# Re-spacing the S5 state steps and splitting the gate and output DMA round trips into finer pieces

A Trainium2 kernel in raw Bass, reviewed for correctness before it was run.

## The reference

~~~python
import math, functools
import jax, jax.numpy as jnp
from jax import lax
import numpy as np
D_MODEL = 1024
BATCH = 1
SEQ = 2048
DEPTH = 1
DEC_BATCH = 8
DEC_SEQ = 16
PAST_LEN = 512
CHUNK = 64
HEAD_DIM = 64
N_FOX_HEADS = 8
FOX_WIDTH = N_FOX_HEADS * HEAD_DIM
SSM_CH_PER_GROUP = 16
SSM_GROUPS = 16
SSM_WIDTH = SSM_GROUPS * SSM_CH_PER_GROUP
SSM_STATE = 64
N_MEM_HEADS = 4
MEM_WIDTH = N_MEM_HEADS * HEAD_DIM
N_MEM = 256
MIX_WIDTH = FOX_WIDTH + SSM_WIDTH + MEM_WIDTH
Q_BLOCK = 128
EPS = 1e-6
IN_SIZES = (FOX_WIDTH, FOX_WIDTH, FOX_WIDTH, FOX_WIDTH, N_FOX_HEADS, SSM_WIDTH, SSM_WIDTH, MEM_WIDTH, MEM_WIDTH)
IN_COLS = 4 * FOX_WIDTH + N_FOX_HEADS + 2 * SSM_WIDTH + 2 * MEM_WIDTH
kernel_name = "hybrid_fox_s5_memory_stream_step"
def rms_norm(x, g):
    xf = x.astype(jnp.float32)
    y = xf * lax.rsqrt(jnp.mean(xf * xf, axis=-1, keepdims=True) + EPS)
    return (y * g.astype(jnp.float32)).astype(x.dtype)
def split_columns(z):
    offs = []
    o = 0
    for s in IN_SIZES[:-1]:
        o += s
        offs.append(o)
    return jnp.split(z, offs, axis=-1)
def fox_block(q, k, v, cq, ck, q_pos, k_pos):
    s = jnp.einsum('bqhd,bkhd->bhqk', q, k).astype(jnp.float32) * (HEAD_DIM ** -0.5)
    s = s + jnp.swapaxes(cq, 1, 2)[..., :, None] - jnp.swapaxes(ck, 1, 2)[..., None, :]
    mask = k_pos[None, :] <= q_pos[:, None]
    p = jax.nn.softmax(jnp.where(mask, s, -jnp.inf), axis=-1)
    return jnp.einsum('bhqk,bkhd->bqhd', p.astype(v.dtype), v)
def fox_attention_prompt(q, k, v, logf):
    B, T, H, Dh = q.shape
    nb = T // Q_BLOCK
    c = jnp.cumsum(logf, axis=1)
    qb = jnp.swapaxes(q.reshape(B, nb, Q_BLOCK, H, Dh), 0, 1)
    cb = jnp.swapaxes(c.reshape(B, nb, Q_BLOCK, H), 0, 1)
    pos = jnp.arange(T)
    pb = pos.reshape(nb, Q_BLOCK)
    out = lax.map(lambda a: fox_block(a[0], k, v, a[1], c, a[2], pos), (qb, cb, pb))
    return jnp.swapaxes(out, 0, 1).reshape(B, T, H, Dh)
def fox_attention_sample(q, k, v, logf, cache_k, cache_v, cache_logf):
    P = cache_k.shape[1]
    T = q.shape[1]
    k_all = jnp.concatenate([cache_k.astype(k.dtype), k], axis=1)
    v_all = jnp.concatenate([cache_v.astype(v.dtype), v], axis=1)
    c_all = jnp.cumsum(jnp.concatenate([cache_logf.astype(jnp.float32), logf], axis=1), axis=1)
    return fox_block(q, k_all, v_all, c_all[:, P:], c_all, P + jnp.arange(T), jnp.arange(P + T))
def _complex_affine_combine(e1, e2):
    a1r, a1i, b1r, b1i = e1
    a2r, a2i, b2r, b2i = e2
    ar = a2r * a1r - a2i * a1i
    ai = a2r * a1i + a2i * a1r
    br = a2r * b1r - a2i * b1i + b2r
    bi = a2r * b1i + a2i * b1r + b2i
    return (ar, ai, br, bi)
def s5_mixer(u, h0_re, h0_im, a_re, a_im, log_dt, b_re, b_im, c_re, c_im, d, w_glu, b_glu):
    f32 = jnp.float32
    B, T, _ = u.shape
    uf = u.astype(f32).reshape(B, T, SSM_GROUPS, SSM_CH_PER_GROUP)
    dt = jnp.exp(log_dt.astype(f32))[:, None]
    ar, ai = a_re.astype(f32), a_im.astype(f32)
    mag = jnp.exp(dt * ar)
    abar_re = mag * jnp.cos(dt * ai)
    abar_im = mag * jnp.sin(dt * ai)
    den = ar * ar + ai * ai
    zr = ((abar_re - 1.0) * ar + abar_im * ai) / den
    zi = (abar_im * ar - (abar_re - 1.0) * ai) / den
    br, bi = b_re.astype(f32), b_im.astype(f32)
    bbar_re = zr[..., None] * br - zi[..., None] * bi
    bbar_im = zr[..., None] * bi + zi[..., None] * br
    bu_re = jnp.einsum('btgp,gnp->btgn', uf, bbar_re)
    bu_im = jnp.einsum('btgp,gnp->btgn', uf, bbar_im)
    a_seq_re = jnp.broadcast_to(abar_re, bu_re.shape)
    a_seq_im = jnp.broadcast_to(abar_im, bu_im.shape)
    acum_re, acum_im, h_re, h_im = lax.associative_scan(
        _complex_affine_combine, (a_seq_re, a_seq_im, bu_re, bu_im), axis=1)
    h0r = h0_re.astype(f32)[:, None]
    h0i = h0_im.astype(f32)[:, None]
    h_re = h_re + acum_re * h0r - acum_im * h0i
    h_im = h_im + acum_re * h0i + acum_im * h0r
    y = (jnp.einsum('gpn,btgn->btgp', c_re.astype(f32), h_re)
         - jnp.einsum('gpn,btgn->btgp', c_im.astype(f32), h_im)
         + d.astype(f32) * uf).reshape(B, T, SSM_WIDTH)
    g = jax.nn.gelu(y)
    out = g * jax.nn.sigmoid(g @ w_glu.astype(f32) + b_glu.astype(f32))
    return out.astype(u.dtype), h_re[:, -1], h_im[:, -1]
def memory_attention(q, mk, mv):
    s = jnp.einsum('bqhd,bkhd->bhqk', q, mk.astype(q.dtype)).astype(jnp.float32) * (HEAD_DIM ** -0.5)
    p = jax.nn.softmax(s, axis=-1)
    return jnp.einsum('bhqk,bkhd->bqhd', p.astype(q.dtype), mv.astype(q.dtype))
def memory_kv(mem, mem_norm, w_mem_kv, mem_k_norm):
    B, M, _ = mem.shape
    kv = rms_norm(mem, mem_norm) @ w_mem_kv
    mk, mv = jnp.split(kv, 2, axis=-1)
    mk = rms_norm(mk.reshape(B, M, N_MEM_HEADS, HEAD_DIM), mem_k_norm)
    return mk, mv.reshape(B, M, N_MEM_HEADS, HEAD_DIM)
def mixer_layer(x, w, fox_attend, h0_re, h0_im, mem_k, mem_v):
    (norm_g, w_in, b_forget, fox_q_norm, fox_k_norm, a_re, a_im, log_dt, b_re, b_im,
     c_re, c_im, d, w_glu, b_glu, mem_q_norm, w_out) = w
    B, T, _ = x.shape
    h = rms_norm(x, norm_g)
    fq, fk, fv, fg, ff, su, sg, mq, mg = split_columns(h @ w_in)
    fq = rms_norm(fq.reshape(B, T, N_FOX_HEADS, HEAD_DIM), fox_q_norm)
    fk = rms_norm(fk.reshape(B, T, N_FOX_HEADS, HEAD_DIM), fox_k_norm)
    fv = fv.reshape(B, T, N_FOX_HEADS, HEAD_DIM)
    logf = jax.nn.log_sigmoid(ff.astype(jnp.float32) + b_forget.astype(jnp.float32))
    fox_out = fox_attend(fq, fk, fv, logf).reshape(B, T, FOX_WIDTH) * jax.nn.silu(fg)
    ssm_y, h_re, h_im = s5_mixer(su, h0_re, h0_im, a_re, a_im, log_dt, b_re, b_im, c_re, c_im, d, w_glu, b_glu)
    ssm_out = ssm_y * jax.nn.silu(sg)
    mq = rms_norm(mq.reshape(B, T, N_MEM_HEADS, HEAD_DIM), mem_q_norm)
    mem_out = memory_attention(mq, mem_k, mem_v).reshape(B, T, MEM_WIDTH) * jax.nn.silu(mg)
    mix = jnp.concatenate([fox_out, ssm_out, mem_out], axis=-1) @ w_out
    return x + mix, fk, fv, logf, h_re, h_im
def setup_inputs(seed: int = 0) -> dict:
    key = jax.random.key(seed)
    ks = jax.random.split(key, 40)
    f32 = jnp.float32
    def nrm(k, shape, scale):
        return scale * jax.random.normal(k, shape, f32)
    inp = {}
    inp["x_prompt"] = nrm(ks[0], (BATCH, SEQ, D_MODEL), 1.0)
    inp["x_sample"] = nrm(ks[1], (DEC_BATCH, DEC_SEQ, D_MODEL), 1.0)
    inp["mem_prompt"] = nrm(ks[2], (BATCH, N_MEM, D_MODEL), 1.0)
    inp["cache_fox_k"] = nrm(ks[3], (DEPTH, DEC_BATCH, PAST_LEN, N_FOX_HEADS, HEAD_DIM), 1.0)
    inp["cache_fox_v"] = nrm(ks[4], (DEPTH, DEC_BATCH, PAST_LEN, N_FOX_HEADS, HEAD_DIM), 1.0)
    inp["cache_fox_logf"] = jax.nn.log_sigmoid(3.0 + nrm(ks[5], (DEPTH, DEC_BATCH, PAST_LEN, N_FOX_HEADS), 1.0))
    inp["state_ssm_re"] = nrm(ks[6], (DEPTH, DEC_BATCH, SSM_GROUPS, SSM_STATE), 0.5)
    inp["state_ssm_im"] = nrm(ks[7], (DEPTH, DEC_BATCH, SSM_GROUPS, SSM_STATE), 0.5)
    inp["cache_mem_k"] = nrm(ks[8], (DEPTH, DEC_BATCH, N_MEM, N_MEM_HEADS, HEAD_DIM), 1.0)
    inp["cache_mem_v"] = nrm(ks[9], (DEPTH, DEC_BATCH, N_MEM, N_MEM_HEADS, HEAD_DIM), 1.0)
    inp["norm_g"] = 1.0 + nrm(ks[10], (DEPTH, D_MODEL), 0.02)
    inp["w_in"] = nrm(ks[11], (DEPTH, D_MODEL, IN_COLS), D_MODEL ** -0.5)
    inp["b_forget"] = jnp.linspace(1.0, 6.0, N_FOX_HEADS, dtype=f32)[None, :] + nrm(ks[12], (DEPTH, N_FOX_HEADS), 0.1)
    inp["fox_q_norm"] = 1.0 + nrm(ks[13], (DEPTH, HEAD_DIM), 0.02)
    inp["fox_k_norm"] = 1.0 + nrm(ks[14], (DEPTH, HEAD_DIM), 0.02)
    inp["ssm_a_re"] = -0.5 + nrm(ks[15], (DEPTH, SSM_GROUPS, SSM_STATE), 0.01)
    inp["ssm_a_im"] = (math.pi * jnp.arange(SSM_STATE, dtype=f32))[None, None, :] + nrm(ks[16], (DEPTH, SSM_GROUPS, SSM_STATE), 0.01)
    inp["ssm_log_dt"] = jax.random.uniform(ks[17], (DEPTH, SSM_GROUPS), f32, math.log(1e-3), math.log(1e-1))
    inp["ssm_b_re"] = nrm(ks[18], (DEPTH, SSM_GROUPS, SSM_STATE, SSM_CH_PER_GROUP), (2 * SSM_CH_PER_GROUP) ** -0.5)
    inp["ssm_b_im"] = nrm(ks[19], (DEPTH, SSM_GROUPS, SSM_STATE, SSM_CH_PER_GROUP), (2 * SSM_CH_PER_GROUP) ** -0.5)
    inp["ssm_c_re"] = nrm(ks[20], (DEPTH, SSM_GROUPS, SSM_CH_PER_GROUP, SSM_STATE), SSM_STATE ** -0.5)
    inp["ssm_c_im"] = nrm(ks[21], (DEPTH, SSM_GROUPS, SSM_CH_PER_GROUP, SSM_STATE), SSM_STATE ** -0.5)
    inp["ssm_d"] = nrm(ks[22], (DEPTH, SSM_GROUPS, SSM_CH_PER_GROUP), 0.5)
    inp["w_glu"] = nrm(ks[23], (DEPTH, SSM_WIDTH, SSM_WIDTH), SSM_WIDTH ** -0.5)
    inp["b_glu"] = nrm(ks[24], (DEPTH, SSM_WIDTH), 0.01)
    inp["mem_norm"] = 1.0 + nrm(ks[25], (DEPTH, D_MODEL), 0.02)
    inp["w_mem_kv"] = nrm(ks[26], (DEPTH, D_MODEL, 2 * MEM_WIDTH), D_MODEL ** -0.5)
    inp["mem_q_norm"] = 1.0 + nrm(ks[27], (DEPTH, HEAD_DIM), 0.02)
    inp["mem_k_norm"] = 1.0 + nrm(ks[28], (DEPTH, HEAD_DIM), 0.02)
    inp["w_out"] = nrm(ks[29], (DEPTH, MIX_WIDTH, D_MODEL), MIX_WIDTH ** -0.5)
    return inp
def reference(x_prompt, x_sample, mem_prompt, cache_fox_k, cache_fox_v, cache_fox_logf,
              state_ssm_re, state_ssm_im, cache_mem_k, cache_mem_v,
              norm_g, w_in, b_forget, fox_q_norm, fox_k_norm, ssm_a_re, ssm_a_im, ssm_log_dt,
              ssm_b_re, ssm_b_im, ssm_c_re, ssm_c_im, ssm_d, w_glu, b_glu,
              mem_norm, w_mem_kv, mem_q_norm, mem_k_norm, w_out):
    xp, xs = x_prompt, x_sample
    pk, pv, pf, pre, pim, pmk, pmv = [], [], [], [], [], [], []
    sk, sv, sf, sre, sim = [], [], [], [], []
    for l in range(DEPTH):
        w = (norm_g[l], w_in[l], b_forget[l], fox_q_norm[l], fox_k_norm[l], ssm_a_re[l], ssm_a_im[l],
             ssm_log_dt[l], ssm_b_re[l], ssm_b_im[l], ssm_c_re[l], ssm_c_im[l], ssm_d[l], w_glu[l], b_glu[l],
             mem_q_norm[l], w_out[l])
        mk, mv = memory_kv(mem_prompt, mem_norm[l], w_mem_kv[l], mem_k_norm[l])
        h0 = jnp.zeros((xp.shape[0], SSM_GROUPS, SSM_STATE), jnp.float32)
        xp, k, v, lf, hr, hi = mixer_layer(xp, w, fox_attention_prompt, h0, h0, mk, mv)
        pk.append(k); pv.append(v); pf.append(lf); pre.append(hr); pim.append(hi)
        pmk.append(mk); pmv.append(mv)
        fox_sample = functools.partial(fox_attention_sample, cache_k=cache_fox_k[l],
                                       cache_v=cache_fox_v[l], cache_logf=cache_fox_logf[l])
        xs, k, v, lf, hr, hi = mixer_layer(xs, w, fox_sample, state_ssm_re[l], state_ssm_im[l],
                                           cache_mem_k[l], cache_mem_v[l])
        sk.append(k); sv.append(v); sf.append(lf); sre.append(hr); sim.append(hi)
    y_prompt, y_sample = xp, xs
    fox_k_prompt, fox_v_prompt, fox_logf_prompt = jnp.stack(pk), jnp.stack(pv), jnp.stack(pf)
    ssm_re_prompt, ssm_im_prompt = jnp.stack(pre), jnp.stack(pim)
    mem_k_prompt, mem_v_prompt = jnp.stack(pmk), jnp.stack(pmv)
    fox_k_sample, fox_v_sample, fox_logf_sample = jnp.stack(sk), jnp.stack(sv), jnp.stack(sf)
    ssm_re_sample, ssm_im_sample = jnp.stack(sre), jnp.stack(sim)
    return (y_prompt, y_sample, fox_k_prompt, fox_v_prompt, fox_logf_prompt, ssm_re_prompt, ssm_im_prompt,
            mem_k_prompt, mem_v_prompt, fox_k_sample, fox_v_sample, fox_logf_sample, ssm_re_sample, ssm_im_sample)
_drawn_inputs = setup_inputs
def setup_inputs(seed=0):
    import zlib
    import numpy as np
    out = dict(_drawn_inputs(seed))
    spreads = {}
    factors = {'cache_fox_logf': 4.755,
     'norm_g': 2.862,
     'fox_q_norm': 8.0,
     'fox_k_norm': 2.923,
     'ssm_a_re': 16.203,
     'w_glu': 3.486,
     'b_glu': 64.0,
     'mem_norm': 2.776,
     'mem_q_norm': 8.0,
     'mem_k_norm': 2.693}
    for name, (base, spread) in spreads.items():
        noise = np.random.default_rng([zlib.crc32(name.encode()), seed]).standard_normal(out[name].shape)
        drawn = base * np.exp(spread * noise) if base else spread * noise
        out[name] = __import__('jax').numpy.asarray(drawn.astype(out[name].dtype))
    for name, factor in factors.items():
        out[name] = (out[name] * factor).astype(out[name].dtype)
    return out
~~~

## The kernel before

This version passed the check below.

Parts that the change does not touch are left out, as marked.

~~~python
from contextlib import ExitStack
import numpy as np
import concourse.bass as bass
from concourse import mybir
P = 128
D_MODEL = 1024
KC = D_MODEL // P
SEQ = 2048
DEC_BATCH = 8
DEC_SEQ = 16
TOKENS = SEQ + DEC_BATCH * DEC_SEQ
TILES = TOKENS // P
PROMPT_TILES = SEQ // P
PAST = 512
HD = 64
FOX_HEADS = 8
FOX = FOX_HEADS * HD
GROUPS = 16
CH = 16
SSM = GROUPS * CH
STATE = 64
MEM_HEADS = 4
MEM = MEM_HEADS * HD
N_MEM = 256
EPS = 1e-6
MASKED = -1e30
C_FQ, C_FK, C_FV, C_FG = 0, FOX, 2 * FOX, 3 * FOX
C_FF = 4 * FOX
C_SU = C_FF + FOX_HEADS
C_SG = C_SU + SSM
C_MQ = C_SG + SSM
C_MG = C_MQ + MEM
C_END = C_MG + MEM
# ... lines 34 to 36 left out
ALU = mybir.AluOpType
ACT = mybir.ActivationFunctionType
AX = mybir.AxisListType
class Place:
# ... lines 41 to 47 left out
    def sb(self, name, shape, dt=F32):
        return self.stack.enter_context(self.nc.sbuf_tensor(f"{self.prefix}_{name}", shape, dt))
    def ps(self, name, shape, dt=F32):
        return self.stack.enter_context(self.nc.psum_tensor(f"{self.prefix}_{name}", shape, dt))
    def sem(self, name):
        self.sems.append(self.nc.alloc_semaphore(name=f"{self.prefix}_{name}"))
# ... lines 54 to 56 left out
PASSES = ("state", "keys", "values", "queries", "memkv", "memq", "gate")
COLUMNS = {"state": ((C_FF, FOX_HEADS + 2 * SSM),), "keys": ((C_FK, FOX),), "values": ((C_FV, FOX),),
           "queries": ((C_FQ, FOX),), "memq": ((C_MQ, 2 * MEM),), "gate": ((C_FG, FOX),), "memkv": ((0, 2 * MEM),)}
HEADS = {"keys": FOX_HEADS, "queries": FOX_HEADS, "memq": MEM_HEADS, "memkv": MEM_HEADS}
ROOM = 26624
CONSTS = 8
GATED = {"state": SSM, "memq": MEM, "gate": FOX}
WIDE = 512 + FOX_HEADS
MEM_TILE = TILES
PARTS = ((0, 3), (3, 6), (6, 8))
SPLIT = ("keys", "queries", "memkv", "memq")
LOADED = 7
# ... lines 69 to 140 left out
LEVELS = (SEQ // 16).bit_length() - 1
PREP_TAIL = 1 + 4 + 6 + 2 + 12 + 12
SCAN = [(True, k) for k in range(LEVELS)] + [(False, k) for k in range(LEVELS - 2, -1, -1)]
def state_steps():
# ... lines 145 to 155 left out
    at = 0
    for g in range(GROUPS // 2):
        main.put(at + g, "s5_wbt", g)
        main.put(at + g + 1, "s5_wbt_read", g)
    main.put(3, "s5_bounce", 0)
    main.put(5, "s5_bounce", 1)
    main.put(7, "s5_bounce", 2)
    main.put(5, "s5_turn_start")
    main.put(6, "s5_start_read")
    at += GROUPS // 2 + 2
    for n in range(4):
        main.put(at + 2 + 2 * n, "s5_u", n)
    for n in range(4):
        main.put(at + 8 + 2 * n, "s5_toep_zero", n)
    for g in range(GROUPS // 2):
        main.put(at + 2 * g, "s5_kern", g)
        main.put(at + 2 * g + 1, "s5_kern_read", 2 * g)
        main.put(at + 2 * g + 1, "s5_kern_read", 2 * g + 1)
    at += GROUPS + 1
    main.put(at, "s5_skip")
    main.put(at, "s5_wglu")
    for n in range(4):
        main.put(at + 1 + n, "s5_toep", n)
    at += 6
    for g in range(GROUPS // 2):
        main.put(at + g, "s5_drive", g)
        main.put(at + g + 1, "s5_drive_read", g)
    at += GROUPS // 2 + 1
    main.put(at, "s5_start")
    at += 1
    for up, k in SCAN:
        for half in range(2):
            main.put(at, "s5_scan", up, k, half)
            at += 1
    main.put(at, "s5_ends")
    main.put(at + 2, "s5_turn_ends")
    main.put(at + 4, "s5_ends_read")
    main.put(at + 5, "s5_store_ends")
    at += 5
    for g in range(GROUPS // 2):
        main.put(at + 2 * g, "s5_y", g)
        main.put(at + 2 * g + 1, "s5_y_read", 2 * g)
        main.put(at + 2 * g + 1, "s5_y_read", 2 * g + 1)
    for k in range(4):
        s = at + 4 * k + 6
        main.put(s, "s5_square", k)
        main.put(s + 1, "s5_poly", k, 0)
        main.put(s + 2, "s5_poly", k, 1)
        main.put(s + 3, "s5_tanh", k)
        main.put(s + 4, "s5_gelu", k)
    at += GROUPS + 8
    for n in range(4):
        main.put(at + 2 * n, "s5_y_out", n)
    main.put(at + 12, "s5_y_in", 0)
    main.put(at + 14, "s5_y_in", 1)
    main.put(at + 8, "s5_y_out", 4)
    at += 22
    for n in range(16):
        main.put(at + 3 * n // 4, "s5_glu", n)
        main.put(at + 3 * n // 4 + 1, "s5_glu_tanh", n)
        main.put(at + 3 * n // 4 + 2, "s5_gated", n)
    main.put(at + 8, "s5_store", 0)
    main.put(at + 14, "s5_store", 1)
    return prep.listed(), main.listed()
def decay_steps(s):
    s.put(0, "decay_in")
    s.put(0, "decay_abs")
    s.put(1, "decay_exp")
    s.put(2, "decay_ln")
    s.put(3, "decay_logf")
    s.put(4, "decay_logf_out")
    s.put(4, "decay_prefix", 0)
    s.put(5, "decay_prefix", 1)
    s.put(5, "decay_turn_cache")
    s.put(6, "decay_cache_read")
    s.put(7, "decay_sums")
    s.put(8, "decay_rows_in")
    s.put(8, "decay_high")
    s.put(9, "decay_low")
    s.put(10, "decay_turn")
# ... lines 236 to 238 left out
def sample_steps(s, start):
    PERIOD = 9
# ... lines 241 to 268 left out
ROW_C = HD
def before_attention(nc, K, D, I, O):
    items, visits = projection_visits()
    NV = len(visits)
# ... lines 273 to 313 left out
    NX = sum(1 for p, _, _ in items if p == "state")
# ... lines 315 to 345 left out
    L = 16
    PAIRS = GROUPS // 2
    NB = SEQ // L
    NBS = NB + DEC_BATCH
    J = TOKENS // 8
    NS = PAIRS * DEC_BATCH
# ... lines 352 to 354 left out
    ROUND = 12582912.0
    RE, IM = 0, 1
    CHUNK = GROUPS // 4 * J
    C = FOX_HEADS
    NG = TILES * C
    NSC = DEC_BATCH * C
    T = DEC_SEQ
    KT = PAST // P
    HP, MP = FOX_HEADS // 2, MEM_HEADS // 2
    MROWS = MEM_HEADS * T
    KEYS = PAST + T
    TILE = 2 * T
    with ExitStack() as stack:
# ... lines 368 to 382 left out
        th, z = a.sb("th", [P, MEM]), a.sb("z", [P, MEM])
        ssq, var, rstd, half = (a.sb(k, [P, TILES + 2]) for k in ("ssq", "var", "rstd", "half"))
        hs, hv, hr = (a.sb(k, [P, FOX_HEADS]) for k in ("hs", "hv", "hr"))
        gains = a.sb("gains", [P, 2, KC])
# ... lines 387 to 410 left out
        r.at = 17152 + 4352
        K_su, K_sg = r.take(2, 8, J, at=su_at), r.take(2, 8, J, at=sg_at)
        u = r.take(GROUPS, J, at=su_at)
        toep = r.take(GROUPS, L * CH, at=sg_at)
        ca = r.take(2, PAIRS, L + 1, CH, at=ca_at)
        final = r.take(2, J, 8, at=ca_at)
        wbt = r.take(PAIRS, 2, 2, P, at=wbt_at)
        gt = r.take(2, J, at=wbt_at)
        wb = r.take(2, PAIRS, L, CH, at=scan_at)
        kern = r.take(GROUPS, L * CH, rows=CH, at=scan_at)
        scan, before = r.take(2, PAIRS, NBS, at=scan_at), r.take(2, PAIRS, NBS, at=scan_at + 2 * PAIRS * NBS)
        sg_back = r.take(2, 8, J, at=scan_at)
        t1, t2 = r.take(CHUNK), r.take(CHUNK)
        prm = r.take(3, PAIRS)
        are, aim, log_dt = (prm[:, k, :] for k in range(3))
        dt, decay, theta, turns, ang, ang2, mag, cos, sin, den, rden, am1, zr, zi, x1, x2 = (
            r.take(PAIRS) for _ in range(16))
        braw = r.take(2, PAIRS, CH)
        craw_at = r.at
        craw = r.take(2, 2, 2, STATE)
        bbar_at, ct_at = r.at, r.at + 2 * PAIRS * CH
        bbar, ct = r.take(2, PAIRS, CH), r.take(2, PAIRS, CH)
        pw, pw_rev, lvl = r.take(2, L + 1, PAIRS), r.take(2, L, PAIRS), r.take(2, LEVELS, PAIRS)
        skip = r.take(GROUPS, CH, rows=CH)
        hraw, h0 = r.take(2, P, rows=NS), r.take(2, DEC_BATCH, PAIRS)
        end_p, end_s = r.take(2, PAIRS), r.take(2, NS)
        out_p, out_s = r.take(2, P, rows=PAIRS, at=bbar_at), r.take(2, P, rows=NS, at=ct_at)
        wglu, bglu, bhalf = r.take(2, SSM, at=craw_at), r.take(2), r.take(2)
        assert r.at <= ROOM, r.at
        (s_load, s_exp, s_prm, s_trig, s_wb, s_wbt, s_mats, s_ct, s_bc, s_kern, s_kread, s_kdone, s_toep, s_uin, s_h0,
         s_drive, s_dread, s_before, s_y, s_yread, s_ysq, s_poly, s_ytanh, s_gelu, s_yt, s_glu, s_gtanh, s_final, s_ends,
         s_eread, s_stored, s_dve, s_bounce, s_yout, s_aload, s_bload, s_cload, s_zeroed, s_sg, s_start, s_ctread, s_wglu) = (a.sem("s5" + k) for k in (
             "load exp prm trig wb wbt mats ct bc kern kread kdone toep uin h0 drive dread before y yread sq poly "
             "tanh gelu yt glu gtanh final ends eread stored dve bounce yout aload bload cload zeroed sg start ctread wglu").split())
        NA, NB_LOADS, NC_LOADS, NLOAD = 2 + 2, 2 + 1, 4, 1 + 2
        S5_STORES = 2 * (1 + 1) + 2
        r = Room(late_room)
        tri, ones = r.take(P), r.take(P)
        dexp, dabs, lf = r.take(NG), r.take(NG), r.take(NG)
        prefix = r.take(2, C, PROMPT_TILES)
        dparts, dturned = r.take(2, P), r.take(2, P)
        cache = r.take(KT, DEC_BATCH, C)
        srows, ssum, sones = r.take(KEYS, rows=NSC), r.take(KEYS, rows=NSC), r.take(KEYS, rows=NSC)
        (s_cache, s_abs, s_e, s_ln, s_lf, s_dstored, s_dback, s_t, s_rows, s_ones, s_prefix, s_dsum, s_sum, s_dhi, s_parts,
         s_dturn, s_dturned, s_decay) = (a.sem("d" + k) for k in (
             "cache abs exp ln logf stored back turned rows ones prefix total sum hi parts turn out decay").split())
        qn_s, kn_s, mqn_s = r.take(FOX), r.take(FOX), r.take(MEM)
        qt, knt, mqt = r.take(HP, P), r.take(HP, P), r.take(MP, P)
        qblk, mqblk = r.take(HP, TILE), r.take(MP, TILE)
        kc, vc, mk, mv = r.take(KT, FOX), r.take(KT, FOX), r.take(N_MEM // P, MEM), r.take(N_MEM // P, MEM)
        vn, dec = r.take(FOX), r.take(KEYS)
        kt, mkt = r.take(HP, PAST), r.take(MP, N_MEM)
        sel = r.take(FOX_HEADS, T)
        top, negmax, dens, rdens, mneg, mden, mrden = (r.take(2) for _ in range(7))
        probs, mprobs = r.take(KEYS), r.take(N_MEM)
        pt, ptn, mpt = r.take(KT, P), r.take(P), r.take(2, MROWS)
        out, mout = r.take(P), r.take(P, rows=MROWS)
        assert r.at <= ROOM - 4 * SEQ, r.at
# ... lines 469 to 484 left out
        def _(sp):
            for what, *n in order:
# ... lines 487 to 503 left out
                if what == "parameters":
                    with nc.allow_non_contiguous_dma(reason="parameters: a thousand words each"):
# ... lines 506 to 523 left out
                        elif n[0] == 11:
                            sp.dma_start(skip.rearrange("q g p -> q (g p)"),
                                         I["ssm_d"][0].rearrange("g p -> (g p)").partition_broadcast(CH)).then_inc(s_load, 16)
                        else:
                            k = n[0] - 12
# ... lines 529 to 594 left out
                if what == "s5_bounce":
                    sp.wait_ge(s_tev, turns_upto(pass_start["keys"] - 1))
                    c = n[0]
                    if c < 2:
                        sp.dma_start(D.ssm_in[:, c * P:(c + 1) * P, :].rearrange("s p j -> p s j"), K_su[:, c, :, :])\
                            .then_inc(s_bounce, 16)
                    else:
                        sp.dma_start(D.sg, K_sg[:, :, :, :]).then_inc(s_sg, 16)
                if what == "s5_u":
                    sp.wait_ge(s_bounce, 32)
                    for s in (2 * n[0], 2 * n[0] + 1):
                        sp.dma_start(u[s * CH:(s + 1) * CH, :, :], D.ssm_in[s, :, :].rearrange("(g q) j -> q g j", q=CH))\
                            .then_inc(s_uin, 16)
                if what == "s5_wglu":
                    sp.wait_ge(s_ctread, 2)
                    for c in range(2):
                        sp.dma_start(wglu[:, c, :], I["w_glu"][0, c * P:(c + 1) * P, :]).then_inc(s_wglu, 16)
                if what == "s5_toep":
                    sp.wait_ge(s_kdone, 1)
                    sp.wait_ge(s_zeroed, 4)
                    for s in (2 * n[0], 2 * n[0] + 1):
                        sp.dma_start(toep[s * CH:(s + 1) * CH, :, s * CH:], kern[:, :, 0:(L - s) * CH]).then_inc(s_toep, 16)
                if what == "s5_store_ends":
                    sp.wait_ge(s_eread, 4)
                    for k, (po, so) in enumerate((("ssm_re_prompt", "ssm_re_sample"), ("ssm_im_prompt", "ssm_im_sample"))):
                        sp.dma_start(O[po][0, 0].rearrange("(g r) n -> g (r n)", r=2), out_p[:, k, :]).then_inc(s_stored, 16)
                        sp.dma_start(O[so][0].rearrange("b (g r) n -> (b g) (r n)", r=2), out_s[:, k, :]).then_inc(s_stored, 16)
                if what == "s5_y_out" and n[0] < 4:
                    sp.wait_ge(s_gelu, 4)
                    for s in (2 * n[0], 2 * n[0] + 1):
                        sp.dma_start(D.ssm_out[s, :, :].rearrange("(g q) j -> q g j", q=CH), u[s * CH:(s + 1) * CH, :, :])\
                            .then_inc(s_yout, 16)
                if what == "s5_y_out" and n[0] == 4:
                    sp.wait_ge(s_y, GROUPS)
                    sp.wait_ge(s_sg, 16)
                    sp.dma_start(sg_back[:, :, :, :], D.sg).then_inc(s_yt, 16)
                if what == "s5_y_in":
                    c = n[0]
                    sp.wait_ge(s_yout, 16 * 8)
                    sp.dma_start(K_su[:, c, :, :], D.ssm_out[:, c * P:(c + 1) * P, :].rearrange("s p j -> p s j"))\
                        .then_inc(s_yt, 16)
                if what == "s5_store":
                    m = n[0]
                    sp.wait_ge(s_final, 8 * (m + 1))
                    sp.dma_start(D.ssm[m * P:(m + 1) * P, :], final[:, m, :, :].rearrange("p j s -> p (j s)"))\
                        .then_inc(s_stored, 16)
                if what == "decay_in":
                    s5_done(sp)
                    for k in range(KT):
                        sp.dma_start(cache[:, k, :, :], D.cache_logf[:, k * P:(k + 1) * P, :].rearrange("b p h -> p b h"))\
                            .then_inc(s_cache, 16)
                if what == "decay_logf_out":
                    sp.wait_ge(s_lf, 1)
                    sp.dma_start(D.o_logf_s, lf[:, PROMPT_TILES * C:NG]).then_inc(s_dback, 16)
                    sp.dma_start(D.o_logf.rearrange("(t p) h -> p t h", p=P),
                                 lf[:, 0:PROMPT_TILES * C].rearrange("p (t h) -> p t h", h=C)).then_inc(s_dstored, 16)
                if what == "decay_rows_in":
                    sp.wait_ge(s_dback, 16)
                    for b in range(DEC_BATCH):
                        sp.dma_start(srows[b * C:(b + 1) * C, PAST:],
                                     D.o_logf_s[b * DEC_SEQ:(b + 1) * DEC_SEQ, :].rearrange("t h -> h t"),
                                     allow_slow_non_contiguous=True).then_inc(s_dback, 16)
                if what == "decay_out":
# ... lines 658 to 708 left out
        def _(pe):
            X = nc.tensor
            for what, *n in order:
# ... lines 712 to 813 left out
                if what == "s5_kern":
# ... lines 815 to 821 left out
                    for c in (RE, IM):
                        for r in range(2):
                            rows_g = slice(r * STATE, (r + 1) * STATE)
                            last = X.matmul(b_ps[(2 * g + r) % 3][0:CH, 0:L * CH], bbar[rows_g, c, g, :],
                                            ca[rows_g, c, g, 0:L, :].rearrange("p t q -> p (t q)"),
                                            start=c == RE, stop=c == IM)
# ... lines 828 to 851 left out
                if what == "s5_y":
# ... lines 853 to 855 left out
                        pe.wait_ge(s_eread, 4)
                    if g >= 1:
                        pe.wait_ge(s_yread, 2 * g)
                    for r in range(2):
                        halves = u[:, 2 * g + r, :].rearrange("p (c b) -> p b c", b=2)
                        for b in range(2):
                            for k in range(b + 1):
                                X.matmul(b_ps[(2 * g + r) % 3][:, b * NBS:(b + 1) * NBS],
                                         toep[:, 2 * g + r, (b - k) * P:(b - k + 1) * P], halves[:, k, :],
                                         start=b == 0, stop=False)
                    for b in range(2):
                        for c in (RE, IM):
                            for r in range(2):
                                rows_g = slice(r * STATE, (r + 1) * STATE)
                                last = X.matmul(b_ps[(2 * g + r) % 3][:, b * NBS:(b + 1) * NBS],
                                                ca[rows_g, c, g, 1 + 8 * b:9 + 8 * b, :].rearrange("p t q -> p (t q)"),
                                                before[rows_g, c, g, :], start=False, stop=b == 1 and c == IM)
                                if b == 1 and c == IM:
                                    last.then_inc(s_y, 1)
                if what == "s5_glu":
                    i = n[0]
                    m, s = i // 8, i % 8
                    if i == 0:
                        pe.wait_ge(s_yt, 16 * 3)
                        pe.wait_ge(s_wglu, 32)
                        pe.wait_ge(s_yread, GROUPS)
                    if i >= 2:
                        pe.wait_ge(s_gtanh, i - 1)
                    for c in range(2):
                        last = X.matmul(b_ps[i % 2][:, 0:J], wglu[:, c, m * P:(m + 1) * P], K_su[:, c, s, :],
                                        start=c == 0, stop=c == 1)
                    last.then_inc(s_glu, 1)
                if what == "decay_turn_cache":
                    pe.wait_ge(s_cache, 16 * KT)
                    pe.wait_ge(s_gtanh, 16)
                    for k in range(KT):
                        last = X.transpose(b_ps[2][0:NSC, k * P:(k + 1) * P],
                                           cache[:, k, :, :].rearrange("p b h -> p (b h)"), K.ident[:, :])
                    last.then_inc(s_t, 1)
                if what == "decay_sums":
                    pe.wait_ge(s_prefix, 1)
                    pe.wait_ge(s_ones, 5)
                    by_h = lf[:, 0:PROMPT_TILES * C].rearrange("p (t h) -> p h t", h=C)
                    X.matmul(b_ps[0][:, 0:P], tri, by_h, start=True, stop=False)
                    X.matmul(b_ps[0][:, 0:P], ones, prefix[:, 1, :, :], start=False, stop=True).then_inc(s_dsum, 1)
                if what == "decay_turn":
                    pe.wait_ge(s_parts, 1)
# ... lines 903 to 929 left out
                if what == "smp_scores":
# ... lines 931 to 940 left out
                    else:
                        pe.wait_ge(s_tev, turns_upto(pass_start["memkv"] - 1))
                    pairs = [(h, slice(h * TILE, (h + 1) * TILE)) for h in range(HP)]
                    sel_h, rep_h = sel.rearrange("p h t -> p (h t)"), rep[:, :, :].rearrange("p h t -> p (h t)")
                    for h, rows in pairs:
# ... lines 946 to 972 left out
                if what == "smp_values":
# ... lines 974 to 976 left out
                    pe.wait_ge(s_pread2, b + 1)
                    pairs = [(slice(h * TILE, (h + 1) * TILE), slice(h * P, (h + 1) * P)) for h in range(HP)]
                    for k in range(KT):
                        for rows, cols in pairs:
# ... lines 981 to 989 left out
        def _(act):
            F = nc.scalar.activation
            act.dma_start(gains[:, 0, :], I["norm_g"][0].rearrange("(c p) -> p c", p=P), allow_slow_non_contiguous=True)\
                .then_inc(s_norm, 16)
            for what, *n in order:
# ... lines 995 to 1033 left out
                if what == "first":
# ... lines 1035 to 1046 left out
                    if p in GATED:
# ... lines 1048 to 1054 left out
                        F(sq if p == "gate" else th[:, :], src[:, at:at + m], ACT.Tanh,
                          scale=half[:, t:t + 1]).then_inc(s_th, 1)
                    if p in ("values", "memkv"):
                        act.wait_ge(s_out[v % 2], 16 * stored_upto(v - 1, v % 2))
# ... lines 1059 to 1063 left out
                if what == "turn":
# ... lines 1065 to 1073 left out
                    if p == "state":
                        for c in range(2):
                            F(K_su[:, c, :, t * 16:t * 16 + 16], tr_ps[b][:, c, :].rearrange("p (j s) -> p s j", s=8),
                              ACT.Copy)
                        F(K_sg[:, :, :, t * 16:t * 16 + 16].rearrange("p c s j -> p c j s"),
# ... lines 1079 to 1148 left out
        def _(dve):
            V = nc.vector
# ... lines 1151 to 1164 left out
            def preparation():
# ... lines 1166 to 1198 left out
                def by_pair(x):
                    return x[:, 0:PAIRS * CH].rearrange("p (g q) -> p g q", g=PAIRS)
                dve.wait_ge(s_bload, 16 * NB_LOADS)
                do(V.tensor_scalar(bhalf, bglu, 0.5, None, ALU.mult))
                z_re, z_im = (z_[:, :, None].to_broadcast([P, PAIRS, CH]) for z_ in (zr, zi))
                p, q = by_pair(t1), by_pair(t2)
                mul(p, braw[:, RE, :, :], z_re)
# ... lines 1206 to 1213 left out
                for r in range(2):
                    rr = slice(r * STATE, (r + 1) * STATE)
                    last = V.tensor_copy(ct[rr, :, :, :].rearrange("p k g q -> p (k g) q"),
                                         tr_ps[1][rr, :, :].rearrange("p k t -> p (k t)")
                                         .rearrange("p (m w) -> p m w", w=2 * CH)[:, :, r * CH:(r + 1) * CH])
                    last.then_inc(s_ctread, 1)
                dve.wait_ge(s_ctread, 2)
# ... lines 1221 to 1240 left out
                QP = PAIRS // 2
                for h in range(2):
                    g = slice(h * QP, (h + 1) * QP)
                    full = [P, QP, L, CH]
                    p, q = (t[:, 0:QP * L * CH].rearrange("p (g s q) -> p g s q", g=QP, s=L) for t in (t1, t2))
                    rev = [pw_rev[:, k, :, g].rearrange("p s g -> p g s")[:, :, :, None].to_broadcast(full) for k in (RE, IM)]
                    bb = [bbar[:, k, g, None, :].to_broadcast(full) for k in (RE, IM)]
# ... lines 1248 to 1261 left out
                for h in range(2):
                    g = slice(h * QP, (h + 1) * QP)
                    full = [P, QP, L + 1, CH]
                    p, q = (t[:, :].rearrange("p (g s q) -> p g s q", g=QP, s=L + 1) for t in (t1, t2))
                    fw = [pw[:, k, :, g].rearrange("p s g -> p g s")[:, :, :, None].to_broadcast(full) for k in (RE, IM)]
# ... lines 1267 to 1283 left out
            for what, *n in order:
# ... lines 1285 to 1318 left out
                if what == "first":
# ... lines 1320 to 1324 left out
                    if p == "state":
# ... lines 1326 to 1330 left out
                        V.scalar_tensor_tensor(K.logits[:, t * C:(t + 1) * C], src[:, 0:C], rstd[:, t:t + 1], bias[:, :],
                                               ALU.mult, ALU.add).then_inc(s_logit, 1)
                        V.tensor_scalar(z[:, :], g_ps[g_banks[v][1]][:, 0:SSM], half[:, t:t + 1], None,
                                        ALU.mult).then_inc(s_z, 1)
                        dve.wait_ge(s_z, gates_upto(v))
# ... lines 1336 to 1343 left out
                    if p in ("memq", "gate"):
                        at, m = (0, FOX) if p == "gate" else (MEM, MEM)
                        dve.wait_ge(s_th, gates_upto(v))
                        V.tensor_scalar(qn if p == "gate" else z[:, :], src[:, at:at + m], half[:, t:t + 1], None,
                                        ALU.mult).then_inc(s_z, 1)
                if what == "second":
# ... lines 1350 to 1381 left out
                if what == "s5_kern_read":
                    g = n[0]
                    dve.wait_ge(s_kern, 2 * (g // 2) + 2)
                    V.tensor_copy(kern[:, g, :], b_ps[g % 3][0:CH, 0:L * CH]).then_inc(s_kread, 1)
                if what == "s5_skip":
                    dve.wait_ge(s_load, 16 * NLOAD)
                    tt16 = t1[0:CH, 0:GROUPS * CH].rearrange("p (g q) -> p g q", g=GROUPS)
                    mul(tt16, skip, K.ident[0:CH, None, 0:CH].to_broadcast([CH, GROUPS, CH]))
                    dve.wait_ge(s_kread, GROUPS)
                    V.tensor_tensor(kern[:, :, 0:CH], kern[:, :, 0:CH], tt16, ALU.add).then_inc(s_kdone, 1)
                if what == "s5_drive_read":
                    g = n[0]
# ... lines 1394 to 1438 left out
                        V.tensor_copy(out_p[:, k, :], b_ps[1][0:PAIRS, k * P:(k + 1) * P]).then_inc(s_eread, 1)
                        V.tensor_copy(out_s[:, k, :], b_ps[2][0:NS, k * P:(k + 1) * P]).then_inc(s_eread, 1)
                if what == "s5_y_read":
                    g = n[0]
                    dve.wait_ge(s_y, 2 * (g // 2) + 2)
                    V.tensor_copy(u[:, g, :].rearrange("p (c b) -> p b c", b=2),
                                  b_ps[g % 3][:, 0:2 * NBS].rearrange("p (b c) -> p b c", b=2)).then_inc(s_yread, 1)
                if what == "s5_poly":
                    k, which = n
                    if which == 0:
                        dve.wait_ge(s_ysq, k + 1)
                        do(V.tensor_scalar(t1, t1, 0.044715, 1.0, ALU.mult, ALU.add))
                    else:
                        V.tensor_tensor(t2, t1, ys(k), ALU.mult).then_inc(s_poly, 1)
                if what == "s5_gelu":
                    k = n[0]
                    dve.wait_ge(s_ytanh, k + 1)
                    V.scalar_tensor_tensor(ys(k), t1, 1.0, ys(k), ALU.add, ALU.mult).then_inc(s_gelu, 1)
                if what == "s5_gated":
                    i = n[0]
                    m, s = i // 8, i % 8
                    w = t2[:, (i % 2) * J:(i % 2 + 1) * J]
                    if i == 0:
                        dve.wait_ge(s_yt, 16 * 3)
                    do(V.scalar_tensor_tensor(w, K_su[:, m, s, :], 0.25, sg_back[:, m, s, :], ALU.mult, ALU.mult))
                    dve.wait_ge(s_gtanh, i + 1)
                    V.scalar_tensor_tensor(final[:, m, :, s], gt[:, i % 2, :], 1.0, w, ALU.add, ALU.mult).then_inc(s_final, 1)
                if what == "decay_abs":
                    s5_done(dve)
                    dve.wait_ge(s_logit, TILES)
                    V.scalar_tensor_tensor(dabs, K.logits[:, :], -1.0, K.logits[:, :], ALU.mult, ALU.max).then_inc(s_abs, 1)
                if what == "decay_logf":
                    dve.wait_ge(s_ln, 1)
                    V.scalar_tensor_tensor(lf, K.logits[:, :], 0.0, dabs, ALU.min, ALU.subtract).then_inc(s_lf, 1)
                if what == "decay_prefix" and n[0] == 0:
                    dve.wait_ge(s_lf, 1)
                    do(V.memset(prefix[:, 1, :, 0:1], 0.0))
                    do(V.tensor_copy(prefix[:, 1, :, 1:], lf[:, 0:(PROMPT_TILES - 1) * C].rearrange("p (t h) -> p h t", h=C)))
                    for d, (x, y) in ((1, (1, 0)), (2, (0, 1))):
                        do(V.tensor_copy(prefix[:, y, :, 0:d], prefix[:, x, :, 0:d]))
                        do(V.tensor_tensor(prefix[:, y, :, d:], prefix[:, x, :, d:], prefix[:, x, :, 0:PROMPT_TILES - d], ALU.add))
                if what == "decay_prefix" and n[0] == 1:
                    for d, (x, y) in ((4, (1, 0)), (8, (0, 1))):
                        do(V.tensor_copy(prefix[:, y, :, 0:d], prefix[:, x, :, 0:d]))
                        do(V.tensor_tensor(prefix[:, y, :, d:], prefix[:, x, :, d:], prefix[:, x, :, 0:PROMPT_TILES - d], ALU.add))
                    dve.sem_inc(s_prefix, 1)
                if what == "decay_cache_read":
# ... lines 1486 to 1513 left out
                if what == "smp_blocks":
# ... lines 1515 to 1519 left out
                    for r in range(2):
                        rr = slice(r * HD, (r + 1) * HD)
                        V.tensor_copy(qblk[rr, :, r * T:(r + 1) * T], qt[rr, :, b * T:(b + 1) * T])
                        last = V.tensor_copy(mqblk[rr, :, r * T:(r + 1) * T], mqt[rr, :, b * T:(b + 1) * T])
# ... lines 1524 to 1554 left out
        def _(pool):
            G = nc.gpsimd
# ... lines 1557 to 1567 left out
            for what, *n in order:
                if what == "x":
# ... lines 1570 to 1575 left out
                    pool.wait_ge(s_rms, 2 * j + 2)
                    G.tensor_scalar(half[:, t:t + 1], rstd[:, t:t + 1], 0.5, None, ALU.mult).then_inc(s_rstd, 1)
                if what == "first" and visits[n[0]][0] in HEADS:
                    v = n[0]
# ... lines 1580 to 1637 left out
GROUPS_OF_ROUNDS = (
# ... lines 1639 to 1641 left out
LAST_GROUPS = (
# ... lines 1643 to 1696 left out
def attention_and_output(nc, K, D, w_out):
    NPAIR = FOX_HEADS // 2
    MQ = SEQ // 2
    RING = 5
    TURNS = 2
    SUMS = 4
    LANE = HD + 2
    rounds, groups = attention_rounds()
    order = attention_order(rounds)
    SLOTS = max(sum(len(r.blocks) for r in g) for g in groups)
# ... lines 1707 to 1734 left out
    NP = max(len(p) for p in pairs_of)
    def pair_at(d, x):
        return [p[0] for p in pairs_of[d]].index((x.kind, x.t // 2))
    with ExitStack() as stack:
# ... lines 1739 to 1764 left out
        LOADS, VLOADS, STORES, FILLS = 7, 8, 2, (2, 3)
# ... lines 1766 to 1782 left out
        TAIL = first_group[FOX_HEADS - 1]
        SOURCES = ((0, 4), (6, 8), (4, 6))
# ... lines 1785 to 1793 left out
        def load_queries_keys(sp, head):
            h, rows = head % 2, slice(head * HD, (head + 1) * HD)
            def load(dst, src):
                sp.dma_start(dst, src).then_inc(s_load[h], 16)
# ... lines 1798 to 1806 left out
        def load_values(sp, head):
            h, i = head % 2, head // 2
            rows = slice(i * HD, (i + 1) * HD)
            def vload(dst, src):
                sp.dma_start(dst, src).then_inc(s_vload[h], 16)
# ... lines 1812 to 1832 left out
        def load_mix(sp, o):
# ... lines 1834 to 1837 left out
            else:
# ... lines 1839 to 1842 left out
                for d in (fox,) if mem is None else (fox, mem):
                    sp.wait_ge(s_tail[d], 16 * (2 if any(m for _, m in LAST_GROUPS[d]) else 1))
            rows = slice(t * P, (t + 1) * P)
            for dst, src in ((fox_in[u][:, 0, :], D.fox), (fox_in[u][:, 1, :], D.fox_gate),
                             (mem_in[u][:, 0, :], D.mem), (mem_in[u][:, 1, :], D.mem_gate)):
# ... lines 1848 to 1909 left out
        def _(pe):
            X = nc.tensor
            for what, s, *rest in order:
                if what == "scores":
# ... lines 1914 to 1925 left out
                    for x, k0, n, at in r.banks[i]:
                        bank, q, keys = s_ps[g % RING], slice(x.t * P, (x.t + 1) * P), slice(k0 * P, (k0 + n) * P)
                        if x.kind == "fox":
                            X.matmul(bank[:, at:at + n, :], qa[h][:, q], ka[h][:, keys], start=True, stop=False)
# ... lines 1930 to 1979 left out
                if what == "product":
# ... lines 1981 to 1987 left out
                    for c in range(KC):
                        cols = slice(h * 512, (h + 1) * 512)
                        for k, (ms, ws) in enumerate(((mh, w_hi[c][:, cols]), (ml, w_hi[c][:, cols]), (mh, w_lo[:, c, cols]))):
                            last = X.matmul(y_ps[h], ms[:, o % 2, c, :], ws, start=(c == 0 and k == 0),
# ... lines 1992 to 1994 left out
        def _(act):
            F = nc.scalar.activation
            for what, s, *rest in order:
# ... lines 1998 to 2026 left out
                if what == "w_split":
                    act.wait_ge(K.s_w[s], 16)
                    act.wait_ge(s_score, bank0[first_round[FOX_HEADS - 1]])
                    cols = slice(rest[0] * 512, (rest[0] + 1) * 512)
                    F(w_hi[s][:, cols], w_raw[:, s, cols], ACT.Copy).then_inc(s_wh, 1)
                if what == "mixed":
# ... lines 2033 to 2045 left out
        def _(pool):
            G = nc.gpsimd
# ... lines 2048 to 2060 left out
        def _(dve):
            V = nc.vector
            for what, s, *rest in order:
# ... lines 2064 to 2124 left out
                if what == "y":
                    o, u, h = s, s % 2, rest[0]
                    dve.wait_ge(s_g[h], o + 1)
                    if h == 0:
# ... lines 2129 to 2131 left out
                        else:
                            dve.wait_ge(s_turn, turn0[-1])
                    cols = slice(h * 512, (h + 1) * 512)
                    V.tensor_tensor(y[:, u, cols], y_ps[h], x_in[u][:, cols], ALU.add).then_inc(s_y[h], 1)
class Names:
    pass
def build(nc, I, O):
    K, D = Names(), Names()
    with ExitStack() as stack:
        a = Place(nc, stack, "all")
        def scratch(name, shape):
            return nc.dram_tensor("scratch_" + name, shape, F32).ap()
# ... lines 2144 to 2150 left out
        D.ssm = scratch("ssm", (SSM, TOKENS))
        D.xt, D.sg = scratch("xt", (TILES + 2, 2, P, KC, P)), scratch("sg", (P, 2, 8, TOKENS // 8))
        D.ssm_in, D.ssm_out = scratch("ssm_in", (8, SSM, TOKENS // 8)), scratch("ssm_out", (8, SSM, TOKENS // 8))
        x, xs = I["x_prompt"].rearrange("b s d -> (b s) d"), I["x_sample"].rearrange("b s d -> (b s) d")
        D.x, D.xs = x, xs
# ... lines 2156 to 2188 left out
_INS = ["x_prompt", "x_sample", "mem_prompt", "cache_fox_k", "cache_fox_v", "cache_fox_logf",
# ... lines 2190 to 2193 left out
_OUTS = [("y_prompt", (1, SEQ, D_MODEL)), ("y_sample", (DEC_BATCH, DEC_SEQ, D_MODEL)),
# ... lines 2195 to 2202 left out
def kernel(**inputs):
# ... lines 2204 to 2207 left out
    ins = {n: nc.dram_tensor(f"in_{n}", arrays[f"in_{n}"].shape, F32, kind="ExternalInput").ap() for n in _INS}
    outs = {n: nc.dram_tensor(f"out_{n}", shape, F32, kind="ExternalOutput").ap() for n, shape in _OUTS}
# ... lines 2210 to 2213 left out
~~~

## The change

The change spreads the S5 work more evenly over the shared step order. The drive matmuls start later, so the Toeplitz loads have time to land. The cheap high scan levels take one slot for both halves, and the slots saved become slack before the end states are turned. The output bounce becomes eight single-DMA steps and the read-back becomes four half-channel loads. The gate comes back in four quarters, each on its own semaphore, so that the first gated products need not wait for the whole gate tensor.

~~~diff
--- before.py
+++ after.py
@@ -175,9 +175,9 @@
     main.put(at, "s5_skip")
     main.put(at, "s5_wglu")
     for n in range(4):
         main.put(at + 1 + n, "s5_toep", n)
-    at += 6
+    at += 9
     for g in range(GROUPS // 2):
         main.put(at + g, "s5_drive", g)
         main.put(at + g + 1, "s5_drive_read", g)
     at += GROUPS // 2 + 1
@@ -185,9 +185,10 @@
     at += 1
     for up, k in SCAN:
         for half in range(2):
             main.put(at, "s5_scan", up, k, half)
-            at += 1
+            at += half if k > 1 else 1
+    at += 6
     main.put(at, "s5_ends")
     main.put(at + 2, "s5_turn_ends")
     main.put(at + 4, "s5_ends_read")
     main.put(at + 5, "s5_store_ends")
@@ -203,14 +204,14 @@
         main.put(s + 2, "s5_poly", k, 1)
         main.put(s + 3, "s5_tanh", k)
         main.put(s + 4, "s5_gelu", k)
     at += GROUPS + 8
+    for n in range(8):
+        main.put(at + n, "s5_y_out", n)
     for n in range(4):
-        main.put(at + 2 * n, "s5_y_out", n)
-    main.put(at + 12, "s5_y_in", 0)
-    main.put(at + 14, "s5_y_in", 1)
-    main.put(at + 8, "s5_y_out", 4)
-    at += 22
+        main.put(at + 10 + 2 * n, "s5_y_in", n // 2, n % 2)
+        main.put(at + 19 + 3 * n, "s5_sg_in", n // 2, n % 2)
+    at += 23
     for n in range(16):
         main.put(at + 3 * n // 4, "s5_glu", n)
         main.put(at + 3 * n // 4 + 1, "s5_glu_tanh", n)
         main.put(at + 3 * n // 4 + 2, "s5_gated", n)
@@ -441,8 +442,9 @@
          s_drive, s_dread, s_before, s_y, s_yread, s_ysq, s_poly, s_ytanh, s_gelu, s_yt, s_glu, s_gtanh, s_final, s_ends,
          s_eread, s_stored, s_dve, s_bounce, s_yout, s_aload, s_bload, s_cload, s_zeroed, s_sg, s_start, s_ctread, s_wglu) = (a.sem("s5" + k) for k in (
              "load exp prm trig wb wbt mats ct bc kern kread kdone toep uin h0 drive dread before y yread sq poly "
              "tanh gelu yt glu gtanh final ends eread stored dve bounce yout aload bload cload zeroed sg start ctread wglu").split())
+        s_sgin = [a.sem(f"s5sgin{h}") for h in range(4)]
         NA, NB_LOADS, NC_LOADS, NLOAD = 2 + 2, 2 + 1, 4, 1 + 2
         S5_STORES = 2 * (1 + 1) + 2
         r = Room(late_room)
         tri, ones = r.take(P), r.take(P)
@@ -618,21 +620,22 @@
                     sp.wait_ge(s_eread, 4)
                     for k, (po, so) in enumerate((("ssm_re_prompt", "ssm_re_sample"), ("ssm_im_prompt", "ssm_im_sample"))):
                         sp.dma_start(O[po][0, 0].rearrange("(g r) n -> g (r n)", r=2), out_p[:, k, :]).then_inc(s_stored, 16)
                         sp.dma_start(O[so][0].rearrange("b (g r) n -> (b g) (r n)", r=2), out_s[:, k, :]).then_inc(s_stored, 16)
-                if what == "s5_y_out" and n[0] < 4:
+                if what == "s5_y_out":
+                    s = n[0]
                     sp.wait_ge(s_gelu, 4)
-                    for s in (2 * n[0], 2 * n[0] + 1):
-                        sp.dma_start(D.ssm_out[s, :, :].rearrange("(g q) j -> q g j", q=CH), u[s * CH:(s + 1) * CH, :, :])\
-                            .then_inc(s_yout, 16)
-                if what == "s5_y_out" and n[0] == 4:
+                    sp.dma_start(D.ssm_out[s, :, :].rearrange("(g q) j -> q g j", q=CH), u[s * CH:(s + 1) * CH, :, :])\
+                        .then_inc(s_yout, 16)
+                if what == "s5_sg_in":
+                    m, s = n[0], slice(n[1] * 4, n[1] * 4 + 4)
                     sp.wait_ge(s_y, GROUPS)
                     sp.wait_ge(s_sg, 16)
-                    sp.dma_start(sg_back[:, :, :, :], D.sg).then_inc(s_yt, 16)
+                    sp.dma_start(sg_back[:, m, s, :], D.sg[:, m, s, :]).then_inc(s_sgin[2 * m + n[1]], 16)
                 if what == "s5_y_in":
-                    c = n[0]
+                    c, s = n[0], slice(n[1] * 4, n[1] * 4 + 4)
                     sp.wait_ge(s_yout, 16 * 8)
-                    sp.dma_start(K_su[:, c, :, :], D.ssm_out[:, c * P:(c + 1) * P, :].rearrange("s p j -> p s j"))\
+                    sp.dma_start(K_su[:, c, s, :], D.ssm_out[s, c * P:(c + 1) * P, :].rearrange("s p j -> p s j"))\
                         .then_inc(s_yt, 16)
                 if what == "s5_store":
                     m = n[0]
                     sp.wait_ge(s_final, 8 * (m + 1))
@@ -875,9 +878,9 @@
                 if what == "s5_glu":
                     i = n[0]
                     m, s = i // 8, i % 8
                     if i == 0:
-                        pe.wait_ge(s_yt, 16 * 3)
+                        pe.wait_ge(s_yt, 16 * 4)
                         pe.wait_ge(s_wglu, 32)
                         pe.wait_ge(s_yread, GROUPS)
                     if i >= 2:
                         pe.wait_ge(s_gtanh, i - 1)
@@ -1458,9 +1461,10 @@
                     i = n[0]
                     m, s = i // 8, i % 8
                     w = t2[:, (i % 2) * J:(i % 2 + 1) * J]
                     if i == 0:
-                        dve.wait_ge(s_yt, 16 * 3)
+                        dve.wait_ge(s_yt, 16 * 4)
+                    dve.wait_ge(s_sgin[i // 4], 16)
                     do(V.scalar_tensor_tensor(w, K_su[:, m, s, :], 0.25, sg_back[:, m, s, :], ALU.mult, ALU.mult))
                     dve.wait_ge(s_gtanh, i + 1)
                     V.scalar_tensor_tensor(final[:, m, :, s], gt[:, i % 2, :], 1.0, w, ALU.add, ALU.mult).then_inc(s_final, 1)
                 if what == "decay_abs":
~~~

## The check

The check is the build for the chip, then a run in the instruction-level simulator with its race detector on. The run must end, and the outputs must be finite and agree with the reference within bounds. The ways it can end:

A. it passes
B. a data race: two accesses to the same memory (SBUF, PSUM or DRAM) that nothing orders, a PSUM bank conflict among them
C. a semaphore race: a wait that different increments can meet, or an increment or clear that is not ordered with a wait and can change what the wait sees
D. deadlock or hang: instructions wait on each other for ever, whether the build finds the cycle, the simulator stops, or the run times out
E. NaN or inf turns up in an output or on the way
F. wrong values: finite, but they differ from the reference by more than the check allows
G. a read of memory that was never written or still holds another tile's data, or an access out of bounds
H. the build refuses the kernel: no space, an operand or instruction that the hardware rules do not allow, or a check of the builder such as low-precision accumulation
I. the chip stops the program with an error

## The review, before the run

**Gate read-back (`sg_back`, at `scan_at`).** It holds 2·8·272 = 4352 words and lies exactly over `scan` plus `before` (2·2176).
- The last readers of `before` are the `s5_y` matmuls. Each quarter still waits for `s_y` at `GROUPS`, and 8 pairs times 2 increments give 16.
- The states in `scan` are consumed before `s5_y`, which waits for `s_eread` 4.
- The DRAM source `D.sg` is ordered by `sp.wait_ge(s_sg, 16)`, fed by one DMA.
- DVE reads quarter `i // 4`. With i = 8m + s this is 2m + s//4, and the writer signals `s_sgin[2 * m + n[1]]` for s in 4·n[1]..4·n[1]+3. The indices agree for all 16 values of i.
- Each semaphore gets one DMA of 16 and is waited at 16, so no other increment can satisfy that wait.

**Read-back of the outputs (`K_su`, over `u`).**
- Eight `s5_y_out` steps send one DMA each, so `s_yout` reaches 128, which is the `16 * 8` that every `s5_y_in` waits for. No load overwrites `u` while a store still reads it.
- `s_gelu` 4 orders the DVE writes of `u` before the stores.
- `s_yt` now counts only the four `y_in` DMAs, 64 in all. Both visible waits became `16 * 4`, the full total, so a partial count cannot pass. The gate no longer counts there and has its own wait in every `s5_gated`.
- The four loads cover c in {0,1} and s in {0..3, 4..7}, so all of `K_su` is written before PE or DVE reads it.

**Shapes.** `D.ssm_out[s, c*P:(c+1)*P, :]` is [4,128,272], rearranged to [128,4,272], which matches `K_su[:, c, s, :]`. `D.sg[:, m, s, :]` and `sg_back[:, m, s, :]` are both [128,4,272].

**Step order and deadlock.** The engines walk one `order`, so if every producer precedes its consumer in it, the waits form no cycle. Counted from the base of the `y_out` block:
- `y_out` is at 0..7 and `y_in` at 10, 12, 14, 16. The first `s5_glu` is at 23.
- `sg_in` is at 19, 22, 25, 28. The gated steps that first need them (i = 0, 4, 8, 12) are at 25, 28, 31, 34.
- The stores are at 31 and 37. They need gated 7 at 30 and gated 15 at 36.

Every producer comes first, so the SP queue never waits on a step placed behind it.

**Scan spacing.** `at += half if k > 1 else 1` parses as a conditional, so both halves share a slot for k > 1. `LEVELS` is 7. Nine entries take one slot and four take two, which makes 17. The old scan took 26, and 17 + 6 + 3 = 26, so `s5_ends` keeps its slot. The halves are put in the same sequence. Several steps already share a slot elsewhere, for example the two `s5_kern_read`.

**Late room reuse.** The decay buffers reuse this memory behind `s5_done`, whose body is not shown. It most likely waits on `s_stored`. The last store follows `s_final` 16, which follows every DVE wait on `s_sgin`. The quarter loads are therefore ordered before reuse through DVE, as the single load was through `s_yt`.

**Drive delay.** The drive steps move three slots later. `drive_read` writes `scan` over `kern`, and the Toeplitz DMAs that read `kern` still precede it in the order.

**Unchanged.** PSUM bank use, `t2` and `gt` double use, and the arithmetic do not change, so numerics cannot move.

**Least trust.** The hidden merge of the step lists deserves the least trust. The tail of the S5 list is one slot longer (23 against 22), and a projection or sample step tied to a fixed slot could now come before its producer. Later placement normally makes the waits of decay and sample safer. Four more semaphores are a space risk against the 256 on the core, of which some are reserved. A hidden third use of `s_yt` would also matter, but both users of the loaded data are visible and updated.

A 89%, B 3%, C 1%, D 4%, E 0.5%, F 1%, G 0.5%, H 1%, I 0%.

Forecast: A.

## The result

The version passed the check.

## An earlier try

An earlier version of this change failed with a semaphore race:

~~~text
SemaphoreRace: SP (I-689) increments semaphore 200:in_s5sgin0 from 16 to 32 and is not ordered after DVE (I-10013)'s wait for it >= 16, which can be met by SP (I-667) (incremented it to 16) and also by this update: on hardware the wait may pass after either.
~~~

From that version to this one:

~~~diff
--- before.py
+++ after.py
@@ -437,19 +437,19 @@
         end_p, end_s = r.take(2, PAIRS), r.take(2, NS)
         out_p, out_s = r.take(2, P, rows=PAIRS, at=bbar_at), r.take(2, P, rows=NS, at=ct_at)
         wglu, bglu, bhalf = r.take(2, SSM, at=craw_at), r.take(2), r.take(2)
         assert r.at <= ROOM, r.at
         (s_load, s_exp, s_prm, s_trig, s_wb, s_wbt, s_mats, s_ct, s_bc, s_kern, s_kread, s_kdone, s_toep, s_uin, s_h0,
          s_drive, s_dread, s_before, s_y, s_yread, s_ysq, s_poly, s_ytanh, s_gelu, s_yt, s_glu, s_gtanh, s_final, s_ends,
          s_eread, s_stored, s_dve, s_bounce, s_yout, s_aload, s_bload, s_cload, s_zeroed, s_sg, s_start, s_ctread, s_wglu) = (a.sem("s5" + k) for k in (
              "load exp prm trig wb wbt mats ct bc kern kread kdone toep uin h0 drive dread before y yread sq poly "
              "tanh gelu yt glu gtanh final ends eread stored dve bounce yout aload bload cload zeroed sg start ctread wglu").split())
-        s_sgin = [a.sem(f"s5sgin{h}") for h in range(2)]
+        s_sgin = [a.sem(f"s5sgin{h}") for h in range(4)]
         NA, NB_LOADS, NC_LOADS, NLOAD = 2 + 2, 2 + 1, 4, 1 + 2
         S5_STORES = 2 * (1 + 1) + 2
         r = Room(late_room)
         tri, ones = r.take(P), r.take(P)
         dexp, dabs, lf = r.take(NG), r.take(NG), r.take(NG)
         prefix = r.take(2, C, PROMPT_TILES)
         dparts, dturned = r.take(2, P), r.take(2, P)
         cache = r.take(KT, DEC_BATCH, C)
         srows, ssum, sones = r.take(KEYS, rows=NSC), r.take(KEYS, rows=NSC), r.take(KEYS, rows=NSC)
@@ -624,19 +624,19 @@
                 if what == "s5_y_out":
                     s = n[0]
                     sp.wait_ge(s_gelu, 4)
                     sp.dma_start(D.ssm_out[s, :, :].rearrange("(g q) j -> q g j", q=CH), u[s * CH:(s + 1) * CH, :, :])\
                         .then_inc(s_yout, 16)
                 if what == "s5_sg_in":
                     m, s = n[0], slice(n[1] * 4, n[1] * 4 + 4)
                     sp.wait_ge(s_y, GROUPS)
                     sp.wait_ge(s_sg, 16)
-                    sp.dma_start(sg_back[:, m, s, :], D.sg[:, m, s, :]).then_inc(s_sgin[n[1]], 16)
+                    sp.dma_start(sg_back[:, m, s, :], D.sg[:, m, s, :]).then_inc(s_sgin[2 * m + n[1]], 16)
                 if what == "s5_y_in":
                     c, s = n[0], slice(n[1] * 4, n[1] * 4 + 4)
                     sp.wait_ge(s_yout, 16 * 8)
                     sp.dma_start(K_su[:, c, s, :], D.ssm_out[s, c * P:(c + 1) * P, :].rearrange("s p j -> p s j"))\
                         .then_inc(s_yt, 16)
                 if what == "s5_store":
                     m = n[0]
                     sp.wait_ge(s_final, 8 * (m + 1))
                     sp.dma_start(D.ssm[m * P:(m + 1) * P, :], final[:, m, :, :].rearrange("p j s -> p (j s)"))\
@@ -1457,19 +1457,19 @@
                     k = n[0]
                     dve.wait_ge(s_ytanh, k + 1)
                     V.scalar_tensor_tensor(ys(k), t1, 1.0, ys(k), ALU.add, ALU.mult).then_inc(s_gelu, 1)
                 if what == "s5_gated":
                     i = n[0]
                     m, s = i // 8, i % 8
                     w = t2[:, (i % 2) * J:(i % 2 + 1) * J]
                     if i == 0:
                         dve.wait_ge(s_yt, 16 * 4)
-                    dve.wait_ge(s_sgin[s // 4], 16 * (m + 1))
+                    dve.wait_ge(s_sgin[i // 4], 16)
                     do(V.scalar_tensor_tensor(w, K_su[:, m, s, :], 0.25, sg_back[:, m, s, :], ALU.mult, ALU.mult))
                     dve.wait_ge(s_gtanh, i + 1)
                     V.scalar_tensor_tensor(final[:, m, :, s], gt[:, i % 2, :], 1.0, w, ALU.add, ALU.mult).then_inc(s_final, 1)
                 if what == "decay_abs":
                     s5_done(dve)
                     dve.wait_ge(s_logit, TILES)
                     V.scalar_tensor_tensor(dabs, K.logits[:, :], -1.0, K.logits[:, :], ALU.mult, ALU.max).then_inc(s_abs, 1)
                 if what == "decay_logf":
                     dve.wait_ge(s_ln, 1)
~~~

## Which parts matter

Each of these was run through the same check:

- the change without its part at lines 622 to 634 (from `if what == "s5_y_out" and n[0] < 4:`) of the kernel before: failed with a data race ("RaceCondition: Single-core race (core 0) / WRITE(s5_room) without proper synchronization with prior op WRITE(s5_room) that updates in_s5yt to 32, but this WRITE only waited on in_s5yt >= 0. Both are SDMA packets (numbered per (queue, engine) ring, over the whole run, in the order their producers registered them): prior is packets on HWDGE queue of SP (qSPDynamicHW) engines 0,1,2,3,4,5,6,7,8,9,10,11,12,13,14,15 (#259 on engine 0); current is packets on HWDGE queue of SP (qSPDynamicHW) engines 0,1,2,3,4,5,6,7,8,9,10,11,12,13,14,15 (#260 on engine 0): same ")
- the change without its part at lines 879 to 1462 (from `pe.wait_ge(s_yt, 16 * 3)`) of the kernel before: failed with a semaphore race ("SemaphoreRace: PE (I-4339) waits for semaphore $182 in_s5yt >= 48, which can be met by SP (I-648) (incremented it to 48) and also by SP (I-656) (incremented it to 64): on hardware the wait may pass after either.")

## Why

The version passed, so the race detector accepted every access the change touches. Five places carried the risk.

**One semaphore per gate quarter.** Each `s5_sg_in` step sends one load with `.then_inc(s_sgin[2 * m + n[1]], 16)`. DVE waits with `dve.wait_ge(s_sgin[i // 4], 16)`. With i = 8m + s, `i // 4` equals 2m + s // 4, so all 16 trips name the quarter they read. Each semaphore receives exactly one increment of 16, so only the right load can meet the wait.

The earlier try decides this point. It had two semaphores, indexed by `n[1]`, and the wait `16 * (m + 1)`. The loads for m = 0 and m = 1 of one half then shared a counter. Nothing on SP held the second load back until DVE had passed its wait for 16. The tool reported that SP takes `in_s5sgin0` "from 16 to 32 and is not ordered after" that wait. The Trainium skill's page "DMA: Bandwidth & Descriptors" gives the mechanism: a DMA's engines finish independently, so a second transfer's early completions can fill the first one's count.

**Full totals on `s_yt`.** The four `s5_y_in` loads now bring it to 64, and PE and DVE both wait for `16 * 4`. In the printed lines the largest value is the only one waited for, so the order of completion does not matter. With the old waits kept, the run failed: PE's wait for 48 could be met by the increment to 48 or by the one to 64. That run stopped at PE. It does not show separately what the missing `s_sgin` wait on DVE would have done.

**SP bodies that match the new step list.** Each `s5_y_out` step now sends one DMA, and each `s5_y_in` loads four of the eight `s` rows of one `c`. With the old SP bodies under the new list, the run failed with a write-write race in `s5_room`.

The counts explain it. Step `s5_y_out` 4 would load the whole gate and bring `s_yt` to 16. The first `s5_y_in` would load all of `K_su[:, 0]` and bring it to 32. The second has the same `c` and the old body ignores `n[1]`, so it would load all of it again. The tool's "updates in_s5yt to 32" fits that first load. In that version no step increments `s_sgin` either, so DVE could not get past its new waits, but the race was reported first.

**Memory that is used twice.**
- `K_su` and `u` both start at `su_at` and both hold 4352 words. The loads wait for `s_yout` at `16 * 8`, which is the total of eight stores. A smaller count would let a load overwrite rows still being stored (not run).
- `sg_back` covers `scan` and `before`, 4352 words in all. Each quarter waits for `s_y` at `GROUPS`, and eight pairs times two increments give 16.

**Step positions.** Each engine walks one `order`. Counted from the first `s5_y_out`, the gate loads stand at 19, 22, 25 and 28, and the products that first need them at 25, 28, 31 and 34. Every SP producer comes before its consumer, so the shown waits form no cycle. A gate load placed after the `s5_store` that depends on it would block SP (not run).

The scan slots, the three slots before the drive and the six after the scan were not left out in any run. The pass shows that they are legal, not that they are needed. The body of `s5_done` and the merge of the step lists are among the lines left out, so their part rests on the pass alone.

## On a chip

No run on a chip is shown and no timing, so whether the new spacing and the finer loads save time is open. The waits on `s_yt`, `s_yout`, `s_sg` and `s_sgin` that the changed bodies use ask for the full total of their DMA semaphores, which is what the Trainium skill's page "DMA: Bandwidth & Descriptors" requires before data counts as landed; the other waits, those in left-out lines among them, are not judged here.

## The review in hindsight

The forecast was right. The deciding step was "Each semaphore gets one DMA of 16 and is waited at 16, so no other increment can satisfy that wait", after matching `2 * m + n[1]` with `i // 4` for all values. That is exactly the property the earlier try lacked. The second step, that `16 * 4` is "the full total, so a partial count cannot pass", is confirmed by the run that kept 48.

One argument is weaker than it reads. On the drive delay the review says that the Toeplitz DMAs "still precede it in the order". Position in the step list rules out waits on later steps, but it does not order SP's transfers against DVE's writes to `scan`; only a semaphore does. The waits of the drive steps are in left-out lines, so the sound statement was that the diff edits no line of the drive bodies and the earlier kernel passed. The late-room paragraph marked its guess about `s5_done` as a guess.

## What to carry to other kernels

When one DMA is split into several, recount its semaphore at every waiter. A wait below the total, with the transfers in flight together, can be met by the wrong one; either wait for the full total or give each piece its own semaphore and wait for that one's full count. Change the step list, the step bodies and the waits together: new steps over old bodies repeated a load into the same buffer, and new increments under old waits made a semaphore race.
